# A change to a kernel

A Trainium2 kernel in raw Bass. Each change is traced through the code before it is run; then its result is given, and at the end why.

## The inputs

From the reference program:

~~~python
D_MODEL = 1024
BATCH = 1
SEQ = 512
DEPTH = 2
GLA_HEADS = 4
GLA_DK = D_MODEL // 2 // GLA_HEADS
GLA_DV = D_MODEL // GLA_HEADS
GLA_GATE_RANK = 16
GLA_TAU = 16.0
GLA_CHUNK = 64
NSA_HEADS = 16
NSA_GROUPS = 4
NSA_HPG = NSA_HEADS // NSA_GROUPS
NSA_HEAD_DIM = D_MODEL // NSA_HEADS
CMP_BLOCK = 32
CMP_STRIDE = 16
CMP_HIDDEN = 256
SLC_BLOCK = 64
SLC_TOP_N = 16
WINDOW = 512
Q_BLOCK = 128
ROPE_THETA = 500000.0
ROT_DIM = NSA_HEAD_DIM // 4
N_EXPERTS = 16
N_EXPERT_GROUPS = 4
EXPERTS_PER_GROUP = N_EXPERTS // N_EXPERT_GROUPS
TOP_K = 2
D_FF_EXPERT = D_MODEL // 4
DN_ALPHA = (2 * DEPTH) ** 0.25
DN_BETA = (8 * DEPTH) ** -0.25
LN_EPS = 1e-5
NEG = -1e30
BIG = 1e30
N_GLA_LAYERS = (DEPTH + 1) // 2
N_NSA_LAYERS = DEPTH // 2
GLA_IN = 2 * GLA_HEADS * GLA_DK + 2 * GLA_HEADS * GLA_DV + GLA_GATE_RANK
NSA_IN = NSA_HEADS * NSA_HEAD_DIM + 6 * NSA_GROUPS * NSA_HEAD_DIM + 3 * NSA_HEADS
HEAD_DIM = 64
ROT_DIM_2 = HEAD_DIM // 4
BLOCK = 128
RMS_EPS = 1e-6
CHUNK = 128
def setup_inputs(seed=0):
    out = dict(first_inputs(seed))
    for name, value in second_inputs(seed + 1).items():
        if name != "x":
            out[name + "_2"] = value
    return out
def setup_inputs(seed=0):
    import zlib
    import numpy as np
    out = dict(_drawn_inputs(seed))
    spreads = {}
    factors = {'ev_conv_ln_g_2': 2.704, 'ev_sinks_2': 4.95, 'ev_conv_ln_b_2': 4.643}
    for name, (base, spread) in spreads.items():
        noise = np.random.default_rng([zlib.crc32(name.encode()), seed]).standard_normal(out[name].shape)
        drawn = base * np.exp(spread * noise) if base else spread * noise
        out[name] = jnp.asarray(drawn.astype(out[name].dtype))
    for name, factor in factors.items():
        out[name] = (out[name] * factor).astype(out[name].dtype)
    return out
~~~

## The kernel

This version passes the check below. Parts that the changes do not touch are left out, as marked.

~~~python
from contextlib import ExitStack
import numpy as np
import concourse.bass as bass
from concourse import mybir
F32 = mybir.dt.float32
F32R = mybir.dt.float32r
U32 = mybir.dt.uint32
ALU = mybir.AluOpType
ACT = mybir.ActivationFunctionType
AX = mybir.AxisListType.X
P = 128
S = 512
NT = S // P
D = 1024
KC = D // P
# ... lines 16 to 21 left out
G_Q, G_K, G_V, G_G, G_R, G_IN = 0, 512, 1024, 2048, 2064, 3088
NCH = S // GC
HD = 64
NH, NG = 16, 4
N_KC, N_VC, N_KS, N_VS, N_KW, N_VW, N_GT, N_IN = 1024, 1280, 1536, 1792, 2048, 2304, 2560, 2608
NC = 32
CB = 32
CST = 16
NE, FF = 16, 256
DFF = 2816
E_K, E_V, E_GA, E_GB, E_IN = 512, 640, 768, 1280, 1792
TAPS = 31
O_K, O_V, O_U, O_G, O_IN = 512, 1024, 1536, 2048, 2560
UNIT = 2048
W2 = 512
CONSTS = {}
# ... lines 38 to 41 left out
CONST_W = sum(w for _, w in CONSTS.values())
def constants():
    f = np.float32
    t = np.zeros((P, CONST_W), f)
    def put(name, a):
        at, w = CONSTS[name]
# ... lines 48 to 79 left out
        self.eng, self.sem, self.n, self.turn = eng, sem, 0, None
# ... lines 81 to 89 left out
def build(nc, a, out):
    with ExitStack() as ctx:
# ... lines 92 to 94 left out
        def S_(name):
            if name not in sems:
                sems[name] = ctx.enter_context(nc.semaphore(name))
            return sems[name]
        ps = [ctx.enter_context(nc.psum_tensor(f"ps{i}", [P, S], F32)) for i in range(8)]
        con = sb("con", [P, CONST_W])
        x = sb("x", [P, NT, D])
        cols_at = nc.sbuf_base
        cols = sb("cols", [P, KC, S])
        acc = sb("acc", [P, NT, D])
        proj = sb("proj", [P, NT, G_IN])
# ... lines 106 to 116 left out
        rowp = sb("rowp", [P, 2, D])
        colp = sb("colp", [P, 2, 9, KC])
        small = sb("small", [P, 1024])
        def cst(name, *shape):
            at, w = CONSTS[name]
            v = con[:, at:at + w]
            return v.rearrange("p (a b) -> p a b", a=shape[0]) if shape else v
        ident = cst("ident")
# ... lines 125 to 133 left out
        misc = small[:, 672:1024]
# ... lines 135 to 141 left out
        UNITS, READS, PIECES = {}, {}, {}
# ... lines 143 to 151 left out
        OUTS = ["gla_out", "nsa_out", "even_out", "odd_out"]
        half_done, product = S_("half_done"), S_("product")
        read_act, read_dve, added = S_("read_act"), S_("read_dve"), S_("added")
        gate_ready, up_ready, silu = S_("gate_ready"), S_("up_ready"), S_("silu")
        h_whole, h_high, h_low = S_("hidden_whole"), S_("hidden_high"), S_("hidden_low")
        y_ready, y_added = S_("down"), S_("down_added")
        def val(at, per=0, i=None):
            return at if i is None or not per else i * per + at
        def linear_used(name, u, half):
            return (product, 4 * (UNITS[name] + u + 1), 4) if half else (half_done, UNITS[name] + u + 1, 1)
# ... lines 162 to 167 stand in the diff
                self.last = [None, None]
        def chunks(eng, n_cols, body):
# ... lines 170 to 188 left out
        def land(sp, n, per, i, dst, src):
            if n >= 2:
                sp.wait_ge(lo_done, val(n - 1, per, i))
# ... lines 192 to 210 left out
        def load_linear(sp, c, name, w, n_cols, after_first=lambda: None):
            wv = w.rearrange("(k p) n -> p k n", p=P)
            def body(u, i, _):
                width = min(S, n_cols - u * S) if i is None else S
                for h in range(2):
                    n = c.n + 2 * u + h
                    cs = bass.ds(val(u * S, 2 * S, i), width)
                    dst = raw[n % 2][:, :].rearrange("p (k n) -> p k n", k=4)[:, :, 0:width]
# ... lines 219 to 223 left out
        def load_ff(sp, c, name, views, n_exp):
            def gate_up(e, i, w, n):
                dst = raw[n % 2][:, :].rearrange("p (k n) -> p k n", k=KC)
# ... lines 227 to 233 left out
            def down(e, i, n):
                dst = raw[n % 2][:, :].rearrange("p (h n) -> p h n", h=2)
# ... lines 236 to 239 left out
        def load_cmp(sp, c):
            for w in ("nsa_w_cmp_k1", "nsa_w_cmp_v1"):
                wv = a[w][0].rearrange("(m p) n -> p m n", p=P)
                for h in range(2):
                    dst = raw[c.n % 2][:, :].rearrange("p (m n) -> p m n", m=8)
                    land(sp, c.n, 0, None, dst, wv[:, 8 * h:8 * h + 8])
                    c.n += 1
        def moe_views(layer):
            g, u, d = a["moe_w_gate"][layer], a["moe_w_up"][layer], a["moe_w_down"][layer]
            def at(e):
# ... lines 250 to 253 left out
        def ffn_views(layer):
# ... lines 255 to 257 left out
            def at(e):
# ... lines 259 to 261 left out
        def norm_rows(n):
            if n < 4:
                return a["ln_g"][n // 2, n % 2], a["ln_b"][n // 2, n % 2]
            return {4: a["ev_norm_g_2"][0], 5: a["ffn_norm_g_2"][0], 6: a["od_norm_g_2"][0],
                    7: a["ffn_norm_g_2"][1], 8: a["final_norm_g_2"]}[n], None
        def bcast(row, n):
            return row.rearrange("(o n) -> o n", o=1).broadcast_to((P, n))
# ... lines 269 to 279 left out
        def linear_pe(pe, c, name, n_cols, turn):
            u0, v0 = UNITS[name], READS[name]
# ... lines 282 to 303 left out
        def linear_evac(eng, c, name, n_cols, which):
            u0 = UNITS[name]
            def body(u, i, next_width):
                width = chunk_width(n_cols, u, i)
                split_chunk(low if which else high, eng, c, name, u, i, next_width, width)
                for t in range(which, NT, 2):
                    eng.wait_ge(product, val(NT * (u0 + u) + t + 1, 2 * NT, i))
                    dst, src = proj[:, t, bass.ds(val(u * S, 2 * S, i), width)], ps[4 - 4 * (u % 2) + t][:, 0:width]
# ... lines 312 to 320 left out
        def wait_alone(eng, sem, value):
            eng.wait_ge(sem, value)
            eng.sem_inc(S_("passed"), 1)
# ... lines 324 to 346 left out
        def turn_pe(pe, name, src, waits, norm=None):
# ... lines 348 to 400 left out
        def norm_count(n, tiles=NT):
            return NT * NORMS.index(n) + tiles
        def is_rms(n):
            return n in (4, 5, 6, 7, 8)
        def stats_dve(dve, ch, n, t, src=None, width=D):
# ... lines 406 to 658 left out
        def gla_pe(pe):
            T = nc.tensor
# ... lines 661 to 708 left out
        def gla_act(act, ch):
# ... lines 710 to 726 left out
            def head(h, last):
# ... lines 728 to 752 left out
        def gla_dve(dve, ch):
# ... lines 754 to 792 left out
            def finish(h):
                dve.wait_ge(S_("g_rstd"), h + 1)
                for t in range(NT):
                    lo, hi = half_bank(t)
                    o = acc[:, t, bass.ds(h * GDV, GDV)]
                    ch.after(V.scalar_tensor_tensor(out=o, in0=ps[5 + t // 2][:, lo:hi], scalar=g_rs[:, t:t + 1],
                                                    in1=norm_g, op0=ALU.mult, op1=ALU.mult))
# ... lines 800 to 806 stand in the diff
            with dve.Fori(0, GH - 1) as i:
# ... lines 808 to 814 left out
        def rope(dve, ch, src, heads, cos, sin, tiles, tmp):
# ... lines 816 to 828 left out
            ch.after(V.tensor_tensor(x2, t4[2], t4[3], ALU.add))
        t_qT = more[:, 0:2048].rearrange("p (j s) -> p j s", j=4)
# ... lines 831 to 836 stand in the diff
        t_l, t_nm = misc[:, 64:96], misc[:, 96:128]
        t_rl = misc[:, 128:136]
        t_sk, t_nsk, t_es = misc[:, 136:140], misc[:, 140:144], misc[:, 144:160]
        t_cl, t_cm, t_cw = misc[:, 160:176], misc[:, 176:192], misc[:, 192:208]
        c_p, c_pT = work[:, 2048:2560], work[:, 2560:3072]
        c_vblk, c_vrep, c_kT = work[:, 3072:3328], work[:, 3328:3584], work[0:HD, 3584:3712]
        c_w2 = proj[:, 0, N_IN:N_IN + 256].rearrange("p (w f d) -> p w f d", w=2, f=2)
# ... lines 844 to 847 left out
        sinks = misc[:, 208:216]
        class Attention:
            def __init__(self, name, turns, heads, k_slots, masks, values, q_of, k_of, band=False, sink=False,
                         cmp_=False):
# ... lines 852 to 858 stand in the diff
                        for t in range(NT):
                            k0 = max(0, t - 1) if band else 0
                            ks = kind if cmp_ else (j if k_slots == heads else 0)
                            at = (k0 - t + 1 if band else k0 - t + 3) * P
                            self.units.append((j, ks, t, k0, t + 1, masks[:, at:at + (t + 1 - k0) * P]))
                self.U = len(self.units)
            def sem(self, what):
# ... lines 866 to 872 stand in the diff
                wait_alone(pe, c.sem("staged"), i + 1)
                for j in range(c.k_slots):
                    for t in range(NT):
# ... lines 876 to 882 stand in the diff
                    ins.then_inc(c.sem("q_turned"), 1)
# ... lines 884 to 889 stand in the diff
                            ins = T.matmul(ps[7][:, at:at + NC], t_qT[0:HD, j, t * P:(t + 1) * P],
                                           c_kT[:, bass.ds(i * NC, NC)], start=True, stop=True)
                    ins.then_inc(c.sem("cmp_scores"), 1)
                def scores(u):
                    j, ks, t, k0, k1, _ = c.units[u]
                    T.matmul(ps[u % 3][:, 0:(k1 - k0) * P], t_qT[0:HD, j, t * P:(t + 1) * P],
                             t_kT[0:HD, ks, k0 * P:k1 * P], start=True, stop=True).then_inc(c.sem("scores"), 1)
                def turn(u):
                    _, _, _, k0, k1, _ = c.units[u]
                    pe.wait_ge(c.sem("probs"), U * i + (u + 1))
                    for k in range(k1 - k0):
                        ins = T.transpose(ps[3 + u % 2][:, k * P:(k + 1) * P], t_p[u % 3][:, k * P:(k + 1) * P], ident)
                    ins.then_inc(c.sem("turned"), 1)
# ... lines 903 to 916 stand in the diff
                    if u + 2 < U:
                        scores(u + 2)
# ... lines 919 to 938 stand in the diff
                act.wait_ge(c.sem("copied"), copied)
# ... lines 940 to 945 stand in the diff
                    A.copy(t_qT[0:HD, j, :], ps[Q_BANKS[j]][0:HD, :]).then_inc(c.sem("q_cols"), 1)
                if c.cmp:
                    act.wait_ge(c.sem("cmp_done"), i + 1)
                    for j in range(4):
# ... lines 950 to 955 stand in the diff
                if c.cmp:
                    act.wait_ge(c.sem("cmp_shifted"), i + 1)
                    A.activation(c_p, c_p, ACT.Exp).then_inc(c.sem("cmp_probs"), 1)
                def exps(u):
                    _, _, _, k0, k1, _ = c.units[u]
                    p = t_p[u % 3][:, 0:(k1 - k0) * P]
                    act.wait_ge(c.sem("masked"), U * i + (u + 1))
                    A.activation(p, p, ACT.Exp, bias=t_nm[:, u:u + 1], scale=-1.0, accum_out=t_l[:, u:u + 1])\
                        .then_inc(c.sem("probs"), 1)
                    if c.sink and u % c.per_head == c.per_head - 1:
                        j = u // c.per_head
# ... lines 967 to 976 stand in the diff
                    if u % 2 == 0:
                        _, _, _, k0, k1, _ = c.units[u]
                        act.wait_ge(c.sem("turned"), U * i + (u + 1))
                        if u >= 3:
# ... lines 981 to 989 stand in the diff
            dve.sem_inc(c.sem("head"), 1)
            if c.cmp:
                dve.sem_inc(c.sem("cmp_done"), 1)
            with dve.Fori(0, c.turns) as i:
                ch.enter(i, per)
                for j in range(c.k_slots):
                    dve.wait_ge(c.sem("k_turned"), c.k_slots * i + (j + 1))
                    V.tensor_copy(t_kT[0:HD, j, :], ps[3 + j][0:HD, :]).then_inc(c.sem("k_cols"), 1)
                def masked(u):
                    _, _, _, k0, k1, mask = c.units[u]
                    if u == 0 and c.sink:
                        wait_alone(dve, c.sem("sink"), 2 * i + 2)
                    if u >= 3:
                        wait_alone(dve, c.sem("turned"), U * i + (u - 2))
                    wait_alone(dve, c.sem("scores"), U * i + (u + 1))
                    first = t_nsk[:, u // c.per_head:u // c.per_head + 1] if c.sink else BIG
                    V.tensor_tensor_reduce(out=t_p[u % 3][:, 0:(k1 - k0) * P], in0=ps[u % 3][:, 0:(k1 - k0) * P],
                                           in1=mask, scale=-1.0, scalar=first, op0=ALU.add, op1=ALU.min,
# ... lines 1008 to 1015 stand in the diff
                    ch.after(V.reciprocal(t_rl[:, 0:n], t_l[:, u0:u0 + n]))
                    if c.cmp:
                        gates = proj[:, :, bass.ds(N_GT + 12 * i + 3 * j + 1, 2)].rearrange("p t k -> p k t")
# ... lines 1019 to 1022 left out
                    if c.cmp:
                        tmp = t_tmp.rearrange("p (u d) -> p u d", d=HD)
                        ch.after(V.tensor_tensor(tmp, o, w, ALU.mult))
                        V.tensor_tensor(hcol, tmp[:, 0:4, :], tmp[:, 4:8, :], ALU.add).then_inc(c.sem("head"), 1)
                    else:
                        V.tensor_tensor(hcol, o, w, ALU.mult).then_inc(c.sem("head"), 1)
                masked(0)
                masked(1)
                if c.cmp:
# ... lines 1032 to 1037 left out
                    V.tensor_tensor(p3, p3, t_cm.rearrange("p (q o) -> p q o", o=1).broadcast_to((P, 16, NC)),
                                    ALU.subtract).then_inc(c.sem("cmp_shifted"), 1)
                pending = []
                for u in range(U):
                    if u + 2 < U:
                        masked(u + 2)
                    if u % 2 == 1:
                        _, _, _, k0, k1, _ = c.units[u]
                        dve.wait_ge(c.sem("turned"), U * i + (u + 1))
                        if u >= 3:
                            dve.wait_ge(c.sem("out"), U * i + (u - 2))
# ... lines 1049 to 1055 stand in the diff
                        pending.append(u // c.per_head)
                for j in pending:
                    head(j)
                if c.cmp:
# ... lines 1060 to 1068 left out
                    dve.wait_ge(c.sem("head"), c.heads * i + (c.heads + 1))
# ... lines 1070 to 1075 left out
                    V.tensor_copy(misc[:, 216:217], t_cw[:, 0:1]).then_inc(c.sem("cmp_done"), 1)
# ... lines 1077 to 1079 left out
        even = Attention("even", 2, 4, 1, cst("band"), lambda i, k: E_V + i * HD, lambda i: i * 256,
# ... lines 1081 to 1083 left out
        def cmp_pe(pe, c):
            T = nc.tensor
            wait_all(pe, linear_done("nsa_in", N_IN))
            for w in range(2):
                pe.wait_ge(S_("cmp_twice"), 2 * w + 2)
                for g in range(NG):
                    for t in range(NT):
                        src = acc[:, t, (4 * w + g) * P:(4 * w + g + 1) * P]
# ... lines 1092 to 1094 left out
            for w in range(2):
                for h in range(2):
                    pe.wait_ge(lo_done, c.n + 1)
                    wv = [q[c.n % 2][:, :].rearrange("p (m n) -> p m n", m=8) for q in (whi, wlo)]
                    for m in range(8):
                        k, at = 4 * w + 2 * h + m // 4, (m % 4) * P
# ... lines 1101 to 1104 left out
            pe.wait_ge(S_("cmp_silu"), 2)
            for n in range(4):
# ... lines 1107 to 1113 stand in the diff
            for g in range(NG):
                for f in range(2):
                    src = c_hTv[:, f, g * P:(g + 1) * P]
                    ins = T.matmul(ps[4][:, g * HD:(g + 1) * HD], src, c_w2[:, 1, f, :], start=(f == 0), stop=(f == 1))
            ins.then_inc(S_("cmp_v"), 1)
            pe.wait_ge(S_("cmp_k_turning"), 1)
            T.transpose(ps[5][0:HD, 0:P], c_row, ident).then_inc(S_("cmp_k_turned"), 1)
# ... lines 1121 to 1124 left out
        def cmp_act(act, c):
# ... lines 1126 to 1128 left out
            for w, off in enumerate((N_KC, N_VC)):
                src = proj[:, :, off:off + 256].rearrange("p t (g d) -> p t g d", d=HD)
                dst = acc[:, :, w * 512:(w + 1) * 512].rearrange("p t (g h d) -> p t g h d", h=2, d=HD)
                for half in range(2):
                    A.copy(dst[:, :, :, half, :], src).then_inc(S_("cmp_twice"), 1)
# ... lines 1134 to 1136 left out
            for k in range(KC):
                act.wait_ge(S_("cmp_blocks"), k // 4 + 1)
                A.copy(chi[:, k, :], cols[:, k, :]).then_inc(S_("cmp_high"), 1)
# ... lines 1140 to 1142 left out
            for w in range(2):
                act.wait_ge(S_("cmp_hidden"), 2 * w + 2)
                A.activation(c_hid[:, w * 256:(w + 1) * 256], ps[w][:, 0:256], ACT.Silu).then_inc(S_("cmp_silu"), 1)
            act.wait_ge(S_("cmp_hid_turned"), 1)
            A.copy(c_hT, ps[2][:, 0:256]).then_inc(S_("cmp_hid_cols"), 1)
# ... lines 1148 to 1152 left out
            A.copy(c_vrep, ps[4][:, 0:256]).then_inc(S_("cmp_v_rows"), 1)
            act.wait_ge(S_("cmp_v_rows"), 1)
            act.wait_ge(S_("cmp_k_turned"), 1)
            A.copy(c_kT, ps[5][0:HD, 0:P]).then_inc(S_("cmp_k_cols"), 1)
# ... lines 1157 to 1163 stand in the diff
            for w in range(2):
                blk = c_blk[w].rearrange("p (m g c) -> p m g c", m=16, g=NG)
                for g in range(NG):
                    dve.wait_ge(S_("cmp_src"), 4 * w + g + 1)
                    for half in range(2):
                        rows = slice(half * HD, (half + 1) * HD)
                        for mh in range(2):
                            src = ps[4 * w + g][rows, :].rearrange("p (c r) -> p c r", r=CST)[:, mh:mh + NC - 1, half::2]
# ... lines 1172 to 1199 left out
        conv_b = w_conv[:, 4 * TAPS:4 * TAPS + 4]
# ... lines 1201 to 1209 left out
        def even_pe(pe):
            T = nc.tensor
# ... lines 1212 to 1224 left out
        def even_conv_back_pe(pe):
            T = nc.tensor
            pe.wait_ge(S_("conv_done"), 4)
            for t in range(NT):
                for k in range(4):
                    ins = T.transpose(ps[t][:, k * P:(k + 1) * P], conv_out[:, k, t * P:(t + 1) * P], ident)
                ins.then_inc(S_("conv_turned"), 1)
        def even_act(act):
            A = nc.scalar
            wait_all(act, linear_done("even_in", E_IN))
            A.activation(proj[:, :, E_GB:E_GB + W2], proj[:, :, E_GB:E_GB + W2], ACT.Sigmoid)\
                .then_inc(S_("even_sigmoid"), 1)
# ... lines 1237 to 1243 stand in the diff
            act.wait_ge(S_("small_low"), 2)
            for k in range(2):
                for n in range(TAPS):
# ... lines 1247 to 1250 left out
                    A.mul(d[:, 0], ident, conv_w[:, 2 + k, n:n + 1]).then_inc(S_("taps_ready"), 1)
                    A.mul(d[:, 1], ident, tap_lo[:, k, n:n + 1]).then_inc(S_("taps_ready"), 1)
# ... lines 1253 to 1256 left out
        def even_dve(dve, ch):
# ... lines 1258 to 1265 left out
                .then_inc(S_("small_low"), 1)
            dve.wait_ge(S_("small_high"), 3)
# ... lines 1268 to 1274 stand in the diff
                ch.after(V.tensor_scalar(o, cT[:, k, 0:S], conv_w[:, k, 0:1], conv_b[:, k:k + 1], ALU.mult, ALU.add))
                for n in range(1, TAPS):
                    ins = V.scalar_tensor_tensor(out=o, in0=cT[:, k, n:n + S], scalar=conv_w[:, k, n:n + 1], in1=o,
                                                 op0=ALU.mult, op1=ALU.add)
                    if n < TAPS - 1:
                        ch.after(ins)
# ... lines 1281 to 1301 stand in the diff
        spatT = cols[:, 0:2, :].rearrange("p a s -> p (a s)")
        spat_b = misc[:, 220:228]
        def sgu_dst(t):
            return proj[:, t, O_G:O_G + W2]
# ... lines 1306 to 1333 stand in the diff
            dve.wait_ge(S_("spatial_turned"), 1)
            up = cst("upper").rearrange("p (o t) -> p o t", o=1).broadcast_to((P, 4, P))
            for h in range(2):
# ... lines 1337 to 1352 stand in the diff
        moe_gate = lambda t, e: gate[:, t, bass.ds(e, 1)]
        @block.sync
        def _(sp):
            c = Count()
# ... lines 1357 to 1363 stand in the diff
                sp.dma_start(wr[:, :, :], a["moe_w_router"].rearrange("(k p) e -> p k e", p=P)).then_inc(S_("params"), 16)
                sp.dma_start(br[:, :], bcast(a["moe_b_router"], NE)).then_inc(S_("params"), 16)
                sp.dma_start(colp[:, 0, 0:4, :], a["ln_g"].rearrange("l i (k p) -> p (l i) k", p=P)).then_inc(S_("params"), 16)
                sp.dma_start(colp[:, 1, 0:4, :], a["ln_b"].rearrange("l i (k p) -> p (l i) k", p=P)).then_inc(S_("params"), 16)
                for n in range(4, 9):
                    sp.dma_start(colp[:, 0, n, :], norm_rows(n)[0].rearrange("(k p) -> p k", p=P)).then_inc(S_("params"), 16)
# ... lines 1370 to 1382 left out
            sp.wait_ge(S_("result"), NT)
            sp.dma_start(out[0].rearrange("(t p) d -> p t d", p=P), acc[:, :, :]).then_inc(S_("stored"), 16)
            sp.wait_ge(S_("stored"), 16)
        @block.tensor
        def _(pe):
# ... lines 1388 to 1399 left out
            turn_pe(pe, "nsa_out", acc, [(nsa.sem("cmp_done"), NG + 1), (nsa.sem("head"), NH + 1)])
            out_pe(pe, c, "nsa_out")
            turn_pe(pe, "n2", acc, [], 2)
            ff_pe(pe, c, "moe1", NE, "n2", lambda: router_pe(pe, 1, "n2"))
# ... lines 1404 to 1411 stand in the diff
            ff_pe(pe, c, "ffn0", DFF // FF, "n5")
            turn_pe(pe, "n6", acc, [], 6)
# ... lines 1414 to 1419 stand in the diff
            ff_pe(pe, c, "ffn1", DFF // FF, "n7")
        @block.scalar
        def _(act):
# ... lines 1423 to 1429 left out
            act.wait_ge(S_("params"), PARAMS)
            nc.scalar.copy(wrh[:, :, :], wr[:, :, :]).then_inc(S_("small_high"), 1)
# ... lines 1432 to 1446 left out
            turn_evac(act, "n4", 0, 4)
# ... lines 1448 to 1456 stand in the diff
            turn_evac(act, "n5", 0, 5)
# ... lines 1458 to 1462 left out
            act.wait_ge(S_("mixer_ready"), 4)
# ... lines 1464 to 1471 left out
        def _(pool):
            ch = Chain(pool, S_("pool"))
            def load_rows(n):
                for i in range(2):
                    pool.dma_start(rowp[:, i, :], bcast(norm_rows(n)[i], D)).then_inc(S_("gain_rows"), 16)
# ... lines 1477 to 1480 left out
            norm_pool(pool, ch, 0)
# ... lines 1482 to 1491 stand in the diff
            norm_pool(pool, ch, 2)
            pool.wait_ge(S_("x_rows"), 3 * NT)
# ... lines 1494 to 1524 stand in the diff
        @block.vector
        def _(dve):
# ... lines 1527 to 1532 left out
            dve.wait_ge(S_("params"), PARAMS)
            gla_dve(dve, ch)
            nc.vector.memset(misc[:, 218:219], 0.0).then_inc(S_("mixer_ready"), 1)
# ... lines 1536 to 1553 left out
            norm34_dve(dve, ch)
# ... lines 1555 to 1564 stand in the diff
            ff_dve(dve, c, "ffn0", DFF // FF, ffn_gate, stats(6), [])
            turn_evac(dve, "n6", 1, 6)
# ... lines 1567 to 1572 stand in the diff
            ff_dve(dve, c, "ffn1", DFF // FF, ffn_gate, stats(8), [])
# ... lines 1574 to 1590 left out
~~~

## The check

Each version is built for the chip and then run in the instruction-level simulator with its race detector on. The run must end, and the outputs must be finite and agree with the reference within bounds. A version can fail by a data race, a semaphore race, a deadlock, NaN or inf, wrong values, a read of memory that it has not written, or a refusal by the build. The simulator fills memory that was never written with NaN and refuses most reads of bytes that still belong to an earlier tile.

## Change 1, to the kernel above

~~~diff
--- before.py
+++ after.py
@@ -162,6 +162,11 @@
         def piece_used(name, e, what):
             e += PIECES[name] + 1
             return {"gate": (gate_ready, 2 * e, 2), "up": (up_ready, 2 * e, 2), "down": (y_ready, 8 * e, 8)}[what]
+        PARAMS = 16 * 13
+        NSA_PARAMS = 16 * 4
+        EVEN_PARAMS = NSA_PARAMS + 16 * 8
+        ODD_PARAMS = EVEN_PARAMS + 16 * 7
+        FINAL_PARAMS = ODD_PARAMS + 16
         class Count:
             def __init__(self):
                 self.n = 0
@@ -800,7 +805,7 @@
                 for t in range(NT):
                     o = acc[:, t, bass.ds(h * GDV, GDV)]
                     ch.after(V.tensor_tensor(o, o, proj[:, t, bass.ds(h * GDV + G_R, GDV)], ALU.mult))
-            dve.wait_ge(S_("consts"), 16)
+            dve.wait_ge(S_("params"), PARAMS)
             begin(0)
             masked(0)
             states(0)
@@ -831,6 +836,8 @@
         t_kT = more[:, 2048:3072].rearrange("p (j s) -> p j s", j=2)
         t_qs = more[:, 3072:4096].rearrange("p (t c) -> p t c", t=NT)
         t_ks = more[:, 4096:4608].rearrange("p (t c) -> p t c", t=NT)
+        t_vs = cols[:, 4, :].rearrange("p (t c) -> p t c", t=NT)
+        t_oT = [cols[0:HD, 5 + n, :] for n in range(2)]
         t_pT = [more[:, 4608 + 512 * i:5120 + 512 * i] for i in range(3)]
         t_p = [work[:, 512 * i:512 * i + 512] for i in range(3)]
         t_tmp = work[:, 1536:2048]
@@ -852,7 +859,7 @@
                 self.name, self.turns, self.heads, self.k_slots = name, turns, heads, k_slots
                 self.values, self.q_of, self.k_of, self.sink, self.cmp = values, q_of, k_of, sink, cmp_
                 kinds = 2 if cmp_ else 1
-                self.per_head = kinds * NT
+                self.kinds, self.per_head = kinds, kinds * NT
                 self.units = []
                 for j in range(heads):
                     for kind in range(kinds):
@@ -866,7 +873,7 @@
                 return S_(self.name + "_" + what)
             def last(self, j):
                 return (j + 1) * self.per_head - 1
-        Q_BANKS = (7, 2, 0, 1)
+        Q_BANKS = (5, 6, 2, 0)
         def attn_pe(pe, c):
             T, U = nc.tensor, c.U
             with pe.Fori(0, c.turns) as i:
@@ -876,7 +883,7 @@
                         ins = T.transpose(ps[3 + j][0:HD, t * P:(t + 1) * P], t_ks[:, t, j * HD:(j + 1) * HD], ident)
                     ins.then_inc(c.sem("k_turned"), 1)
                 for j in range(c.heads):
-                    if c.cmp and j == 2:
+                    if c.cmp and j == 3:
                         wait_alone(pe, c.sem("cmp_done"), i + 1)
                     for t in range(NT):
                         ins = T.transpose(ps[Q_BANKS[j]][0:HD, t * P:(t + 1) * P], t_qs[:, t, j * HD:(j + 1) * HD], ident)
@@ -884,6 +891,7 @@
                 pe.wait_ge(c.sem("q_cols"), c.heads * i + c.heads)
                 pe.wait_ge(c.sem("k_cols"), c.k_slots * i + c.k_slots)
                 if c.cmp:
+                    wait_alone(pe, c.sem("head"), c.heads * i + 1)
                     for t in range(NT):
                         for j in range(4):
                             at = (t * 4 + j) * NC
@@ -903,14 +911,21 @@
                 def values(u):
                     j, ks, t, k0, k1, _ = c.units[u]
                     side = c.sem("keys_act" if u % 2 == 0 else "keys_dve")
-                    pe.wait_ge(side, (U // 2) * i + (u // 2 + 1))
-                    if u % c.per_head == 0:
-                        pe.wait_ge(c.sem("head"), c.heads * i + max(j, 1))
-                    at = (u % c.per_head) * HD
+                    wait_alone(pe, side, (U // 2) * i + (u // 2 + 1))
                     for k in range(k0, k1):
-                        ins = T.matmul(ps[5 + j % 2][:, at:at + HD], t_pT[u % 3][:, (k - k0) * P:(k - k0 + 1) * P],
-                                       proj[:, k, bass.ds(c.values(i, ks), HD)], start=(k == k0), stop=(k == k1 - 1))
+                        ins = T.matmul(ps[5 + u // NT % 2][0:HD, t * P:(t + 1) * P], t_vs[:, k, ks * HD:(ks + 1) * HD],
+                                       t_pT[u % 3][:, (k - k0) * P:(k - k0 + 1) * P], start=(k == k0), stop=(k == k1 - 1))
                     ins.then_inc(c.sem("out"), 1)
+                def back(n):
+                    if n % c.kinds == 0:
+                        wait_alone(pe, c.sem("head"), c.heads * i + (n // c.kinds + 1))
+                    if c.cmp and n == 0:
+                        wait_alone(pe, c.sem("cmp_shifted"), i + 1)
+                    wait_alone(pe, c.sem("o_cols"), (U // NT) * i + (n + 1))
+                    for t in range(NT):
+                        at = ((n % c.kinds) * NT + t) * HD
+                        ins = T.transpose(ps[7][:, at:at + HD], t_oT[n % 2][:, t * P:(t + 1) * P], ident[0:HD, 0:HD])
+                    ins.then_inc(c.sem("o_rows"), 1)
                 scores(0)
                 scores(1)
                 for u in range(U):
@@ -919,20 +934,23 @@
                     turn(u)
                     if u:
                         values(u - 1)
+                    if u >= NT + 2 and (u - 2) % NT == 0:
+                        back((u - 2) // NT - 1)
                 values(U - 1)
+                back(U // NT - 1)
                 if c.cmp:
                     pe.wait_ge(c.sem("cmp_probs"), i + 1)
                     for t in range(NT):
-                        ins = T.transpose(ps[7][:, t * P:(t + 1) * P], c_p[:, t * P:(t + 1) * P], ident)
+                        ins = T.transpose(ps[5][:, t * P:(t + 1) * P], c_p[:, t * P:(t + 1) * P], ident)
                     ins.then_inc(c.sem("cmp_turned"), 1)
                     pe.wait_ge(c.sem("cmp_keys"), i + 1)
                     for t in range(NT):
                         ins = T.matmul(ps[t // 2][:, (t % 2) * 256:(t % 2 + 1) * 256], c_pT[:, t * P:(t + 1) * P],
                                        c_vblk, start=True, stop=True)
                     ins.then_inc(c.sem("cmp_out"), 1)
-        def attn_act(act, c):
+        def attn_act(act, c, staged=lambda: None):
             A, U = nc.scalar, c.U
-            n_k, n_v = len(c.k_of(0)), 4 if c.cmp else 0
+            n_k, n_v = len(c.k_of(0)), c.k_slots + (4 if c.cmp else 0)
             def stage(i, copied):
                 for at, width, dst in c.k_of(i):
                     A.copy(t_ks[:, :, dst:dst + width], proj[:, :, bass.ds(at, width)]).then_inc(c.sem("copied"), 1)
@@ -940,6 +958,7 @@
                 A.mul(t_qs[:, :, 0:c.heads * HD], proj[:, :, bass.ds(c.q_of(i), c.heads * HD)], HD ** -0.5)\
                     .then_inc(c.sem("staged"), 1)
             stage(0, n_k)
+            staged()
             with act.Fori(0, c.turns) as i:
                 for j in range(c.heads):
                     act.wait_ge(c.sem("q_turned"), c.heads * i + (j + 1))
@@ -950,6 +969,9 @@
                         A.copy(c_vblk[j * 32:(j + 1) * 32, j * HD:(j + 1) * HD],
                                c_vrep[j * 32:(j + 1) * 32, bass.ds(i * HD, HD)]).then_inc(c.sem("copied"), 1)
                 act.wait_ge(c.sem("head"), c.heads * i + 1)
+                for n in range(c.k_slots):
+                    A.copy(t_vs[:, :, n * HD:(n + 1) * HD], proj[:, :, bass.ds(c.values(i, n), HD)])\
+                        .then_inc(c.sem("copied"), 1)
                 if c.sink:
                     A.copy(t_sk, sinks[:, bass.ds(i * 4, 4)]).then_inc(c.sem("sink"), 1)
                     A.mul(t_nsk, sinks[:, bass.ds(i * 4, 4)], -1.0).then_inc(c.sem("sink"), 1)
@@ -967,10 +989,17 @@
                         act.wait_ge(c.sem("sink"), 2 * i + 2)
                         A.activation(t_es[:, 4 * j:4 * j + 4], t_nm[:, 4 * j:4 * j + 4], ACT.Exp, bias=t_sk[:, j:j + 1])\
                             .then_inc(c.sem("sink_exp"), 1)
+                def result(n):
+                    act.wait_ge(c.sem("out"), U * i + NT * (n + 1))
+                    if n >= 2:
+                        act.wait_ge(c.sem("o_rows"), (U // NT) * i + (n - 1))
+                    A.copy(t_oT[n % 2], ps[5 + n % 2][0:HD, :]).then_inc(c.sem("o_cols"), 1)
                 exps(0)
                 for u in range(U):
                     if u + 1 < U:
                         exps(u + 1)
+                    if u > NT and u % NT == 1:
+                        result(u // NT - 1)
                     if u == 2:
                         act.wait_ge(c.sem("k_turned"), c.k_slots * i + c.k_slots)
                         stage(i + 1, (n_k + n_v) * (i + 1) + n_k)
@@ -981,9 +1010,10 @@
                             act.wait_ge(c.sem("out"), U * i + (u - 2))
                         A.copy(t_pT[u % 3][:, 0:(k1 - k0) * P], ps[3 + u % 2][:, 0:(k1 - k0) * P])\
                             .then_inc(c.sem("keys_act"), 1)
+                result(U // NT - 1)
                 if c.cmp:
                     act.wait_ge(c.sem("cmp_turned"), i + 1)
-                    A.copy(c_pT, ps[7][:, :]).then_inc(c.sem("cmp_keys"), 1)
+                    A.copy(c_pT, ps[5][:, :]).then_inc(c.sem("cmp_keys"), 1)
         def attn_dve(dve, ch, c):
             V, U = nc.vector, c.U
             per = c.heads * (3 if c.cmp else 2 if c.sink else 1) + (10 if c.cmp else 0)
@@ -1008,8 +1038,8 @@
                                            accum_out=t_nm[:, u:u + 1]).then_inc(c.sem("masked"), 1)
                 def head(j):
                     u0, n = j * c.per_head, c.per_head
-                    dve.wait_ge(c.sem("out"), U * i + (u0 + n))
-                    o = ps[5 + j % 2][:, 0:n * HD].rearrange("p (u d) -> p u d", d=HD)
+                    dve.wait_ge(c.sem("o_rows"), (U // NT) * i + c.kinds * (j + 1))
+                    o = ps[7][:, 0:n * HD].rearrange("p (u d) -> p u d", d=HD)
                     if c.sink:
                         dve.wait_ge(c.sem("sink_exp"), c.heads * i + (j + 1))
                         ch.after(V.tensor_tensor(t_l[:, u0:u0 + n], t_l[:, u0:u0 + n], t_es[:, 4 * j:4 * j + 4], ALU.add))
@@ -1049,7 +1079,7 @@
                         V.tensor_copy(t_pT[u % 3][:, 0:(k1 - k0) * P], ps[3 + u % 2][:, 0:(k1 - k0) * P])\
                             .then_inc(c.sem("keys_dve"), 1)
                     for j in list(pending):
-                        if u >= c.last(j) + 3:
+                        if u >= c.last(j) + 4:
                             head(j)
                             pending.remove(j)
                     if u % c.per_head == c.per_head - 1:
@@ -1107,7 +1137,7 @@
                 ins = T.transpose(ps[2][:, n * P:(n + 1) * P], c_hid[:, n * P:(n + 1) * P], ident)
             ins.then_inc(S_("cmp_hid_turned"), 1)
             pe.wait_ge(S_("cmp_hid_cols"), 3)
-            pe.wait_ge(S_("nsa_params"), 64)
+            pe.wait_ge(S_("mixer_params"), NSA_PARAMS)
             for f in range(2):
                 ins = T.matmul(ps[3][:, 0:HD], c_hT[:, f * P:(f + 1) * P], c_w2[:, 0, f, :], start=(f == 0), stop=(f == 1))
             ins.then_inc(S_("cmp_k"), 1)
@@ -1157,7 +1187,7 @@
             act.wait_ge(S_("mixer_ready"), 2)
         def cmp_dve(dve, ch, c):
             V = nc.vector
-            dve.wait_ge(S_("nsa_params"), 64)
+            dve.wait_ge(S_("mixer_params"), NSA_PARAMS)
             wait_all(dve, linear_done("nsa_in", N_IN))
             for w in range(2):
                 ch.after(V.memset(c_blk[w], 0.0))
@@ -1237,7 +1267,7 @@
             for k in range(4):
                 act.wait_ge(S_("glu_turned"), k + 1)
                 A.copy(cT[:, k, PAD:PAD + S], ps[k][:, :]).then_inc(S_("glu_cols"), 1)
-            act.wait_ge(S_("even_params"), 16 * 8)
+            act.wait_ge(S_("mixer_params"), EVEN_PARAMS)
             A.copy(tap_hi[:, :, :], conv_w[:, 2:4, :]).then_inc(S_("small_high"), 1)
             act.wait_ge(S_("glu_cols"), 4)
             A.copy(c_hi[:, :, :], cT[:, 2:4, :]).then_inc(S_("small_high"), 1)
@@ -1268,7 +1298,7 @@
             V.tensor_tensor(c_lo[:, :, :], cT[:, 2:4, :], c_hi[:, :, :].bitcast(F32), ALU.subtract)\
                 .then_inc(S_("small_low"), 1)
             rope(dve, ch, proj[:, :, 0:640], 10, cst("cos"), cst("sin"), NT, more)
-            dve.wait_ge(S_("even_params"), 16 * 8)
+            dve.wait_ge(S_("mixer_params"), EVEN_PARAMS)
             for k in range(2):
                 dve.wait_ge(S_("glu_cols"), k + 1)
                 o = conv_out[:, k, :]
@@ -1281,21 +1311,16 @@
                     else:
                         ins.then_inc(S_("conv_done"), 1)
             V.memset(misc[:, 218:219], 0.0).then_inc(S_("mixer_ready"), 1)
-        def norm512_act(act, ch, tag, src, dst, silu):
-            A = nc.scalar
+        def norm512_act(act, ch, tag, src, dst):
             for t in range(NT):
                 scale_act(act, ch, tag, t, dst(t), src(t))
-            if silu:
-                for t in range(NT):
-                    act.wait_ge(S_(f"biased{tag}"), t + 1)
-                    A.activation(dst(t), dst(t), ACT.Silu).then_inc(S_(f"done{tag}"), 1)
-        def norm512_pool(pool, ch, tag, dst, last):
+        def norm512_pool(pool, ch, tag, dst):
             for t in range(NT):
                 rstd_pool(pool, tag, t)
             for t in range(NT):
                 pool.wait_ge(S_("scaled"), norm_count(tag, t + 1))
                 ch.after(nc.gpsimd.tensor_tensor(dst(t), dst(t), rowp[:, 0, 0:W2], ALU.mult))
-                nc.gpsimd.tensor_tensor(dst(t), dst(t), rowp[:, 1, 0:W2], ALU.add).then_inc(S_(last), 1)
+                nc.gpsimd.tensor_tensor(dst(t), dst(t), rowp[:, 1, 0:W2], ALU.add).then_inc(S_("biased"), 1)
         def conv_dst(t):
             return acc[:, t, W2:D]
         spat = proj[:, :, O_IN:O_IN + 256].rearrange("p a (b s) -> p a b s", b=2)
@@ -1306,28 +1331,31 @@
         def odd_pe(pe):
             T = nc.tensor
             wait_all(pe, linear_done("odd_in", O_IN))
-            pe.wait_ge(S_("odd_params"), 16 * 7)
+            pe.wait_ge(S_("mixer_params"), ODD_PARAMS)
             for g in range(8):
                 ins = T.transpose(ps[g // 4][:, (g % 4) * P:(g % 4 + 1) * P], spat[:, g // 2, g % 2, :], ident)
             ins.then_inc(S_("spatial_turned"), 1)
             pe.wait_ge(S_("spatial_cols"), 2)
-            pe.wait_ge(S_("sgu_normed"), NT)
+        MIX_BANKS = (0, 1, 2, 7)
+        def odd_mix_pe(pe):
+            T = nc.tensor
+            pe.wait_ge(S_("biased"), 2 * NT)
             for g in range(8):
-                T.matmul(ps[2 + g // 2][:, (g % 2) * 256:(g % 2 + 1) * 256], spatT[:, g * P:(g + 1) * P],
+                T.matmul(ps[MIX_BANKS[g // 2]][:, (g % 2) * 256:(g % 2 + 1) * 256], spatT[:, g * P:(g + 1) * P],
                          proj[:, :, O_G + g * HD:O_G + (g + 1) * HD], start=True, stop=True).then_inc(S_("mixed"), 1)
         def odd_act(act, ch):
             A = nc.scalar
             wait_all(act, linear_done("odd_in", O_IN))
             for t in range(NT):
                 z = proj[:, t, O_G:O_G + W2]
-                A.activation(z, z, ACT.Gelu_apprx_tanh).then_inc(S_("gelu_g"), 1)
+                A.activation(z, z, ACT.Gelu_apprx_tanh).then_inc(S_("gelu"), 1)
             z = proj[:, :, O_U:O_U + W2]
-            A.activation(z, z, ACT.Gelu_apprx_tanh).then_inc(S_("gelu_u"), 1)
-            norm512_act(act, ch, "sgu", sgu_dst, sgu_dst, False)
+            A.activation(z, z, ACT.Gelu_apprx_tanh).then_inc(S_("gelu"), 1)
+            norm512_act(act, ch, "sgu", sgu_dst, sgu_dst)
         def odd_dve(dve, ch):
             V = nc.vector
             for t in range(NT):
-                dve.wait_ge(S_("gelu_g"), t + 1)
+                dve.wait_ge(S_("gelu"), t + 1)
                 stats_dve(dve, ch, "sgu", t, sgu_dst(t), W2)
             wait_all(dve, linear_done("odd_in", O_IN))
             rope(dve, ch, proj[:, :, 0:D], 16, cst("cos"), cst("sin"), NT, more)
@@ -1337,16 +1365,17 @@
                 V.tensor_tensor(spatT[:, h * 512:(h + 1) * 512].rearrange("p (g t) -> p g t", g=4),
                                 ps[h][:, :].rearrange("p (g t) -> p g t", g=4), up, ALU.mult)\
                     .then_inc(S_("spatial_cols"), 1)
-            dve.wait_ge(S_("gelu_u"), 1)
+            V.memset(misc[:, 218:219], 0.0).then_inc(S_("mixer_ready"), 1)
+        def odd_gate_dve(dve):
+            V = nc.vector
+            dve.wait_ge(S_("gelu"), NT + 1)
             for g in range(8):
                 dve.wait_ge(S_("mixed"), g + 1 if g % 2 else g + 2)
                 V.scalar_tensor_tensor(out=acc[:, :, W2 + g * HD:W2 + (g + 1) * HD],
-                                       in0=ps[2 + g // 2][:, (g % 2) * 256:(g % 2 + 1) * 256]
+                                       in0=ps[MIX_BANKS[g // 2]][:, (g % 2) * 256:(g % 2 + 1) * 256]
                                        .rearrange("p (t d) -> p t d", t=NT),
                                        scalar=spat_b[:, g:g + 1], in1=proj[:, :, O_U + g * HD:O_U + (g + 1) * HD],
                                        op0=ALU.add, op1=ALU.mult).then_inc(S_("gated"), 1)
-            V.memset(misc[:, 218:219], 0.0).then_inc(S_("mixer_ready"), 1)
-        PARAMS = 16 * 12
         ctx.enter_context(nc.allow_non_contiguous_dma(reason="a few small tables are read by columns"))
         block = ctx.enter_context(nc.Block())
         ffn_gate = lambda t, e: None
@@ -1357,7 +1386,7 @@
             sp.dma_start(ident, a["consts"][:, 0:P]).then_inc(S_("x_landed"), 16)
             sp.dma_start(x[:, :, :], a["x"][0].rearrange("(t p) d -> p t d", p=P)).then_inc(S_("x_landed"), 16)
             def params():
-                sp.dma_start(con[:, P:CONST_W], a["consts"][:, P:CONST_W]).then_inc(S_("consts"), 16)
+                sp.dma_start(con[:, P:CONST_W], a["consts"][:, P:CONST_W]).then_inc(S_("params"), 16)
                 sp.dma_start(w_up, a["gla_w_gate_up"][0]).then_inc(S_("params"), 16)
                 sp.dma_start(b_gate, bcast(a["gla_b_gate"][0], GH * GDK)).then_inc(S_("params"), 16)
                 sp.dma_start(norm_g, bcast(a["gla_norm_g"][0], GDV)).then_inc(S_("params"), 16)
@@ -1404,8 +1433,9 @@
             turn_pe(pe, "n4", acc, [], 4)
             linear_pe(pe, c, "even_in", E_IN, "n4")
             even_pe(pe)
+            even_conv_back_pe(pe)
+            pe.wait_ge(S_("scaled"), norm_count("conv"))
             attn_pe(pe, even)
-            even_conv_back_pe(pe)
             turn_pe(pe, "even_out", acc, [(S_("doneconv"), NT), (even.sem("head"), 8 + 1)])
             out_pe(pe, c, "even_out")
             turn_pe(pe, "n5", acc, [], 5)
@@ -1414,6 +1444,7 @@
             linear_pe(pe, c, "odd_in", O_IN, "n6")
             odd_pe(pe)
             attn_pe(pe, odd)
+            odd_mix_pe(pe)
             turn_pe(pe, "odd_out", acc, [(S_("gated"), 8), (odd.sem("head"), 8 + 1)])
             out_pe(pe, c, "odd_out")
             turn_pe(pe, "n7", acc, [], 7)
@@ -1448,9 +1479,10 @@
             linear_evac(act, c, "even_in", E_IN, 0)
             even_act(act)
             act.wait_ge(S_("mixer_ready"), 3)
-            attn_act(act, even)
-            act.wait_ge(S_("conv_turned"), NT)
-            norm512_act(act, ch, "conv", lambda t: ps[t][:, :], conv_dst, True)
+            attn_act(act, even, lambda: norm512_act(act, ch, "conv", lambda t: ps[t][:, :], conv_dst))
+            for t in range(NT):
+                act.wait_ge(S_("biased"), t + 1)
+                nc.scalar.activation(conv_dst(t), conv_dst(t), ACT.Silu).then_inc(S_("doneconv"), 1)
             turn_evac(act, "even_out", 0)
             out_act(act, c, "even_out")
             norm_act(act, ch, 5)
@@ -1482,10 +1514,10 @@
             pool.wait_ge(S_("x_rows"), 1 * NT)
             load_rows(1)
             for w, name in enumerate(("nsa_w_cmp_k2", "nsa_w_cmp_v2")):
-                pool.dma_start(c_w2[:, w, :, :], a[name][0].rearrange("(f p) d -> p f d", p=P)).then_inc(S_("nsa_params"), 16)
+                pool.dma_start(c_w2[:, w, :, :], a[name][0].rearrange("(f p) d -> p f d", p=P)).then_inc(S_("mixer_params"), 16)
             for half in range(2):
                 pool.dma_start(c_pe[half * HD:(half + 1) * HD, :], a["nsa_cmp_pe"][0]
-                               .rearrange("(m h) d -> h d m", h=2)[half]).then_inc(S_("nsa_params"), 16)
+                               .rearrange("(m h) d -> h d m", h=2)[half]).then_inc(S_("mixer_params"), 16)
             norm_pool(pool, ch, 1)
             pool.wait_ge(S_("x_rows"), 2 * NT)
             load_rows(2)
@@ -1494,31 +1526,31 @@
             load_rows(3)
             norm_pool(pool, ch, 3)
             norm_pool(pool, ch, 4)
-            pool.dma_start(rowp[:, 0, 0:W2], bcast(a["ev_conv_ln_g_2"][0], W2)).then_inc(S_("even_params"), 16)
-            pool.dma_start(rowp[:, 1, 0:W2], bcast(a["ev_conv_ln_b_2"][0], W2)).then_inc(S_("even_params"), 16)
-            pool.dma_start(sinks, bcast(a["ev_sinks_2"][0], 8)).then_inc(S_("even_params"), 16)
+            pool.dma_start(rowp[:, 0, 0:W2], bcast(a["ev_conv_ln_g_2"][0], W2)).then_inc(S_("mixer_params"), 16)
+            pool.dma_start(rowp[:, 1, 0:W2], bcast(a["ev_conv_ln_b_2"][0], W2)).then_inc(S_("mixer_params"), 16)
+            pool.dma_start(sinks, bcast(a["ev_sinks_2"][0], 8)).then_inc(S_("mixer_params"), 16)
             for k in range(4):
                 pool.dma_start(conv_w[:, k, :], a["ev_conv_w_2"][0][:, k * P:(k + 1) * P].rearrange("n p -> p n"))\
-                    .then_inc(S_("even_params"), 16)
-            pool.dma_start(conv_b, a["ev_conv_b_2"][0].rearrange("(k p) -> p k", p=P)).then_inc(S_("even_params"), 16)
-            norm512_pool(pool, ch, "conv", conv_dst, "biasedconv")
+                    .then_inc(S_("mixer_params"), 16)
+            pool.dma_start(conv_b, a["ev_conv_b_2"][0].rearrange("(k p) -> p k", p=P)).then_inc(S_("mixer_params"), 16)
+            norm512_pool(pool, ch, "conv", conv_dst)
             norm_pool(pool, ch, 5)
-            pool.wait_ge(S_("biasedconv"), NT)
+            pool.wait_ge(S_("biased"), NT)
             pool.wait_ge(S_("stats"), norm_count(5))
-            pool.dma_start(rowp[:, 0, 0:W2], bcast(a["od_sgu_ln_g_2"][0], W2)).then_inc(S_("odd_params"), 16)
-            pool.dma_start(rowp[:, 1, 0:W2], bcast(a["od_sgu_ln_b_2"][0], W2)).then_inc(S_("odd_params"), 16)
-            pool.dma_start(spat_b, a["od_spatial_b_2"][0].rearrange("g t -> t g")).then_inc(S_("odd_params"), 16)
+            pool.dma_start(rowp[:, 0, 0:W2], bcast(a["od_sgu_ln_g_2"][0], W2)).then_inc(S_("mixer_params"), 16)
+            pool.dma_start(rowp[:, 1, 0:W2], bcast(a["od_sgu_ln_b_2"][0], W2)).then_inc(S_("mixer_params"), 16)
+            pool.dma_start(spat_b, a["od_spatial_b_2"][0].rearrange("g t -> t g")).then_inc(S_("mixer_params"), 16)
             for n in range(4):
                 pool.dma_start(spat[:, n, :, :], a["od_spatial_w_2"][0, 2 * n:2 * n + 2].rearrange("g t s -> t g s"))\
-                    .then_inc(S_("odd_params"), 16)
+                    .then_inc(S_("mixer_params"), 16)
             norm_pool(pool, ch, 6)
-            pool.wait_ge(S_("odd_params"), 16 * 7)
-            norm512_pool(pool, ch, "sgu", sgu_dst, "sgu_normed")
+            pool.wait_ge(S_("mixer_params"), ODD_PARAMS)
+            norm512_pool(pool, ch, "sgu", sgu_dst)
             norm_pool(pool, ch, 7)
-            pool.wait_ge(S_("sgu_normed"), NT)
-            pool.dma_start(rowp[:, 0, :], bcast(norm_rows(8)[0], D)).then_inc(S_("final_gain"), 16)
+            pool.wait_ge(S_("biased"), 2 * NT)
+            pool.dma_start(rowp[:, 0, :], bcast(norm_rows(8)[0], D)).then_inc(S_("mixer_params"), 16)
             norm_pool(pool, ch, 8)
-            pool.wait_ge(S_("final_gain"), 16)
+            pool.wait_ge(S_("mixer_params"), FINAL_PARAMS)
             for t in range(NT):
                 pool.wait_ge(S_("scaled"), norm_count(8, t + 1))
                 nc.gpsimd.tensor_tensor(acc[:, t, :], acc[:, t, :], rowp[:, 0, :], ALU.mult).then_inc(S_("result"), 1)
@@ -1555,10 +1587,10 @@
             turn_evac(dve, "n4", 1, 4)
             linear_evac(dve, c, "even_in", E_IN, 1)
             even_dve(dve, ch)
-            attn_dve(dve, ch, even)
             for t in range(NT):
                 dve.wait_ge(S_("conv_turned"), t + 1)
                 stats_dve(dve, ch, "conv", t, ps[t][:, :], W2)
+            attn_dve(dve, ch, even)
             turn_evac(dve, "even_out", 1)
             out_dve(dve, c, "even_out", stats(5))
             turn_evac(dve, "n5", 1, 5)
@@ -1567,6 +1599,7 @@
             linear_evac(dve, c, "odd_in", O_IN, 1)
             odd_dve(dve, ch)
             attn_dve(dve, ch, odd)
+            odd_gate_dve(dve)
             turn_evac(dve, "odd_out", 1)
             out_dve(dve, c, "odd_out", stats(7))
             turn_evac(dve, "n7", 1, 7)
~~~

### Trace

1. The hunks, in order.
 - Parameter totals: PARAMS 13×16; NSA 64, EVEN 192, ODD 304, FINAL 320.
 - gla_dve: "consts" wait becomes "params".
 - New t_vs = cols[:,4] and t_oT = cols[0:64, 5..6].
 - Attention gets kinds; Q_BANKS becomes (5,6,2,0); the cmp_done gate moves to j==3.
 - attn_pe: cmp scores wait on "head"; values now write transposed outputs into banks 5/6; back transposes into bank 7; cmp probabilities turn in bank 5.
 - attn_act: t_vs copies, a staged callback, result, and c_pT read from bank 5.
 - attn_dve: head reads ps[7] after o_rows, at last+4.
 - mixer_params, biased and gelu each merge older semaphores.
 - norm512 loses its silu branch.
 - odd_pe is split, with odd_mix_pe on MIX_BANKS (0,1,2,7); odd_gate_dve is split from odd_dve.
 - Callers: conv transposes, stats and scale move before even attention; odd mix and gate move after odd attention.

2. Can one stage's DMAs satisfy another's mixer_params wait? The NSA total is 4×16=64. The eight even DMAs are issued after `norm_pool(pool, ch, 4)`, which follows the NSA layer whose waits need 64. The odd DMAs follow norm 5's stats, after even attention, so the EVEN waits have been passed. The final gain follows norm 7, after the odd layer. The totals are 64, 192, 304, 320. This closes on those pool lines. For params, const adds one DMA to twelve, and both visible waiters wait for all 208. Any other "consts" waiter would be in a left-out line.

3. biased: the conv loop gives 1..4 and the sgu loop 5..8, both on pool in order. Act waits t+1 for conv and PE waits 8 for sgu. gelu gives 1..4 for G and 5 for U; odd_gate_dve waits 5. These agree.

4. Operands of the new product: lhsT is t_vs[:,k,64 columns] ([128 keys, 64]), rhs is t_pT ([128 keys, 128 queries]), and out is ps[5 or 6][0:64, 128]. back transposes [64,128] with ident[0:64,0:64] to [128,64]. Four tiles of 64 columns times kinds give 256 or 512 columns, within one bank. The column `((n % c.kinds) * NT + t) * HD` matches unit order kind, then t. Legal and consistent.

5. Do banks 5/6 get reused too early? With U=16: values(0..3) fill bank 5 and values(4..7) bank 6. values(8), in PE trip 9, reuses bank 5. PE trip 6 ran back(0), which waits o_cols 1, so result(0) has emptied bank 5. values(12), in trip 13, follows back(1) in trip 10. The final back(3) waits o_cols 4 before the next turn's Q uses banks 5 and 6. This closes.

6. Does the new cycle deadlock? Even, U=16: act trip 5 runs result(0), needing out 4, from PE trip 4's values(3). PE back(0) in trip 6 needs that copy. DVE trip 7 (last(0)+4) runs head(0), needing o_rows 1. back(1) in PE trip 10 needs head +2, available from DVE trip 7. back(2) in trip 14 needs head(1), in DVE trip 11. back(3) needs head(2), in DVE trip 15, which needs back(2). Act result(2), trip 13, needs o_rows 1. For NSA, U=32, per_head 8: head(0) in trip 11 needs o_rows 2 from back(1) in trip 10; back(2) in trip 14 then passes. For U=8 back(0) runs in trip 6, head(0) in trip 7, back(1) at the end. No cycle.

7. Bank 7 inside a turn. `wait_alone(pe, c.sem("head"), c.heads * i + 1)` holds the NSA scores until the previous turn's heads have read bank 7. back(0) waits cmp_shifted, after DVE has consumed the scores (the reading lines are left out). Between heads, `if n % c.kinds == 0` waits for the previous head. So inside attn_pe every writer of bank 7 is held behind head. After the last back there is no head wait in attn_pe.

8. t_vs: act copies it with `copied`, but values(0) waits only for keys_act 1, a later act instruction. The own-queue wait on `copied` occurs at u==2. The Trainium skill calls ScalarE strict FIFO but does not state completion order for this engine. Whether the detector accepts queue order here is open. Overwrite in the next turn is held by the act wait on head.

9. Conv moved ahead: PE transposes into banks 0..3, DVE stats and act scale read them, and PE waits `S_("scaled"), norm_count("conv")` before attention. Banks are safe. The old act wait for conv_turned NT is gone. Tile 0 may be scaled into acc while PE still reads conv_out for tile 3; conv_out's placement is in left-out lines, so this stays open.

10. Odd caller order on PE: `attn_pe(pe, odd)`, then `odd_mix_pe(pe)`, then turn_pe, which alone waits `(odd.sem("head"), 8 + 1)`. odd_mix_pe is printed whole: its only wait is `pe.wait_ge(S_("biased"), 2 * NT)`. Groups g=6 and 7 write ps[MIX_BANKS[3]] = ps[7], columns 0:256 and 256:512.

11. Who still uses ps[7] then? Head totals and two key slots fit two heads per odd turn, though the odd constructor is left out; for any head count the last head is similar. PE's final back(U//NT-1) writes ps[7][:, 0:256] and increments o_rows. DVE then leaves its loop, and `for j in pending: head(j)` waits for those o_rows and reads `ps[7][:, 0:n * HD]`, that is columns 0:256, in the tensor_tensor that increments head. PE meanwhile issues mix g=0..5 into banks 0,1,2 and g=6 into ps[7][:,0:256].

12. Could something else order them? biased reaches 8 from pool's sgu norm, which needs act's scale before odd attention and nothing from the last head. mixed is incremented by PE and waited by DVE, the wrong direction, and only in odd_gate_dve, after attn_dve. back's own head wait covers the previous head only. So DVE's last head read and PE's g=6 write are unordered, on the very same bytes. The PSUM page also makes two engines on one bank and quadrant at once an error. Banks 0,1,2 are different: masked reads precede probs, which turn waits for.

13. Weighing: counts, shapes and the head/back handshake close. The certain fault is the unordered read and overwrite of bank 7 at the end of odd attention, on every schedule. The t_vs and conv_out doubts, if real, would be of the same kind and earlier. Forecast: a data race, reported on PSUM bank 7 between the last head's read and the mix matmul for g=6.

Verdict before the run: it fails with a data race (chance of passing: 5 in 100).

### Result

The version failed with a data race.

~~~text
PsumBankConflict: PSUM bank conflict (core 0): DVE READ(ps7) and the earlier PE WRITE(ps7) both use PSUM bank 7, partitions 0-31, and nothing orders them: the earlier instruction is PE instruction #11521 and engine DVE is only synchronized with PE instructions through #11513.
Prior Instruction I-8159 :  PE Matmult out=[dt.float32@ps7_set+256:[[512, 128], [1, 256]]] in=[dt.float32@proj_set+2496:[[12352, 128], [3088, 4], [1, 64]], dt.float32@cols_set+896:[[4096, 128], [1, 128]]] start_tensor_calc=True stop_tensor_calc=True tile_size=(128, 128) tile_position=(0, 0)  update:S[mixed]++1
Current Instruction I-15019 : DVE TensorTensor out=[dt.float32@acc_set:R[DVE_tmp_15024][[4096, 128], [1024, 4], [1, 64]]] in=[dt.float32@ps7_set:[[512, 128], [1, 256]], dt.float32@small_set+800:[[1024, 128], [1, 4], [0, 64]]] op=AluOpType.mult  update:S[odd_head]++1
~~~

## Trying a fix

Steps 10 to 12 found it. The reader is the last `odd_head` multiply on `ps7`; the reported writer is g=7, at `ps7_set+256` with `cols_set+896`, not the forecast g=6. PE #11521 lies eight past #11513. `odd_mix_pe` needs the final head count before its matmuls.

~~~diff
--- before.py
+++ after.py
@@ -1341,4 +1341,5 @@
             T = nc.tensor
             pe.wait_ge(S_("biased"), 2 * NT)
+            pe.wait_ge(odd.sem("head"), 8 + 1)
             for g in range(8):
                 T.matmul(ps[MIX_BANKS[g // 2]][:, (g % 2) * 256:(g % 2 + 1) * 256], spatT[:, g * P:(g + 1) * P],
~~~

Count 9 is the total `turn_pe` already awaits for `odd_out`: one initial increment plus eight heads. DVE reaches it in `attn_dve`, before `odd_gate_dve` waits for `mixed`, and the last head needs only PE's earlier `back`, so no cycle forms. Both bank 7 matmuls then follow every head read. The remaining risk is a second fault in the later odd gate, `odd_out` or final stages, which the run had not reached. Chance of passing: 88 in 100.

The patched version passed the check.

The run confirms that the added wait clears the report and uncovers no second fault; it was not run on a chip. The patch cures the fault but adds more order than needed. Only g=6 and g=7 write bank 7, so waiting just before g=6 would do; g=0 to 5 can no longer overlap the last head, the only one that the final `back` has not already waited for. Besides `back`, the last head also needs act's `exps`, which writes the `t_l` that it reads; those writes come before `back` through `probs`, so no cycle forms there either.

## Why change 1 failed

The rule that decides, in the message and on the Trainium skill's PSUM page, is that two engines on one bank and quadrant need an order, even at disjoint columns. In the earlier passing kernel the mix stood in `odd_pe`, before attention. On a chip, accesses that overlap in time raise an error and can return wrong data, and g=6 can overwrite columns 0:256 before the head reads them.

The trace in hindsight. The forecast was right, with the right cause. Steps 10 to 12 decided it.

Step 13, "the mix matmul for g=6", does not match the report, which names the next one, g=7, at columns 256:512. The g=6 race is equally unordered in the code.

Step 2, "both visible waiters", holds only if engines are counted: three PARAMS waits are printed, one on act and two on DVE. All ask for 208, so nothing changes.

Steps 8 and 9 left t_vs and conv_out open. The patched version keeps both and passed, so the simulator accepts them. Step 9 rested on left-out lines, as did the odd head count in step 11 and act's call order in step 12.

To carry over. When matmuls are moved behind a pipelined stage and share its PSUM banks, check for each bank and quadrant that both use that the stage's last access by another engine is ordered before the first new write, even if the columns differ.
